# A change to a kernel

A Trainium2 kernel in raw Bass for eight cores. Each change is traced through the code before it is run; then its result is given, and at the end why.

## The inputs

From the reference program:

~~~python
D_MODEL = 1024
BATCH = 1
SEQ = 2048
DEPTH = 1
MIX_WIDTH = D_MODEL
HGRN_WIDTH = D_MODEL // 2
HGRN_EXPAND = 128
HGRN_HEADS = HGRN_WIDTH // HGRN_EXPAND
HGRN_DV = HGRN_WIDTH // HGRN_HEADS
HGRN_CHUNK = 64
FOX_WIDTH = MIX_WIDTH - HGRN_WIDTH
FOX_HEAD_DIM = 64
FOX_HEADS = FOX_WIDTH // FOX_HEAD_DIM
Q_BLOCK = 128
D_FF = 4 * D_MODEL
NORM_EPS = 1e-6
SPLIT_SIZES = (HGRN_WIDTH, HGRN_WIDTH, HGRN_WIDTH, HGRN_WIDTH,
               FOX_WIDTH, FOX_WIDTH, FOX_WIDTH, FOX_HEADS)
IN_COLS = sum(SPLIT_SIZES)
SPLIT_POINTS = tuple(int(v) for v in np.cumsum(SPLIT_SIZES)[:-1])
kernel_name = "hymba_hgrn2_fox_hybrid"
_drawn_inputs = setup_inputs
def setup_inputs(seed: int = 0) -> dict:
    key = jax.random.key(seed)
    ks = jax.random.split(key, 12)
    f32 = jnp.float32
    x = jax.random.normal(ks[0], (BATCH, SEQ, D_MODEL), f32)
    lower_bounds = 0.1 * jax.random.normal(ks[1], (DEPTH, HGRN_WIDTH), f32)
    norm1_w = 1.0 + 0.02 * jax.random.normal(ks[2], (DEPTH, D_MODEL), f32)
    w_in = jax.random.normal(ks[3], (DEPTH, D_MODEL, IN_COLS), f32) * D_MODEL ** -0.5
    fox_f_bias = jax.random.uniform(ks[4], (DEPTH, FOX_HEADS), f32, minval=0.0, maxval=3.0)
    q_norm_w = 1.0 + 0.02 * jax.random.normal(ks[5], (DEPTH, FOX_HEAD_DIM), f32)
    k_norm_w = 1.0 + 0.02 * jax.random.normal(ks[6], (DEPTH, FOX_HEAD_DIM), f32)
    hgrn_norm_w = 1.0 + 0.02 * jax.random.normal(ks[7], (DEPTH, HGRN_DV), f32)
    w_out = jax.random.normal(ks[8], (DEPTH, MIX_WIDTH, D_MODEL), f32) * MIX_WIDTH ** -0.5
    norm2_w = 1.0 + 0.02 * jax.random.normal(ks[9], (DEPTH, D_MODEL), f32)
    w_up = jax.random.normal(ks[10], (DEPTH, D_MODEL, D_FF), f32) * D_MODEL ** -0.5
    w_down = jax.random.normal(ks[11], (DEPTH, D_FF, D_MODEL), f32) * D_FF ** -0.5
    return {"x": x, "lower_bounds": lower_bounds, "norm1_w": norm1_w, "w_in": w_in,
            "fox_f_bias": fox_f_bias, "q_norm_w": q_norm_w, "k_norm_w": k_norm_w,
            "hgrn_norm_w": hgrn_norm_w, "w_out": w_out, "norm2_w": norm2_w,
            "w_up": w_up, "w_down": w_down}
def setup_inputs(seed=0):
    import zlib
    import numpy as np
    out = dict(_drawn_inputs(seed))
    spreads = {}
    factors = {'q_norm_w': 8.0, 'k_norm_w': 8.0, 'hgrn_norm_w': 6.681, 'norm2_w': 3.372}
    for name, (base, spread) in spreads.items():
        noise = np.random.default_rng([zlib.crc32(name.encode()), seed]).standard_normal(out[name].shape)
        drawn = base * np.exp(spread * noise) if base else spread * noise
        out[name] = __import__('jax').numpy.asarray(drawn.astype(out[name].dtype))
    for name, factor in factors.items():
        out[name] = (out[name] * factor).astype(out[name].dtype)
    return out
~~~

## The kernel

This version passes the check below. Parts that the changes do not touch are left out, as marked.

~~~python
from contextlib import ExitStack
import concourse.bass as bass
from concourse import mybir
F32 = mybir.dt.float32
F32R = mybir.dt.float32r
ALU = mybir.AluOpType
ACT = mybir.ActivationFunctionType
AX = mybir.AxisListType
CORES = 8
P = 128
BANK = 512
S = 2048
DM = 1024
DT = DM // P
TT = S // P
OWN = TT // CORES
EARLIER = TT - OWN
HH = 4
FH = 8
FD = 64
# ... lines 21 to 25 left out
LV = 7
# ... lines 27 to 31 left out
FC = DFF // BANK
# ... lines 33 to 45 left out
SLOT = [g % 2 if g <= HF else (g + 1) % 2 if g <= OUT1 else (2, 1, 0)[(g - UP[0]) % 3] for g in range(GROUPS)]
BEFORE = [max((b for b in range(g) if SLOT[b] == SLOT[g]), default=None) for g in range(GROUPS)]
LAST = TT - 2
JOBS = [(g, n) for g in (HQ, HG, FQ, HF0, FK, FV) for n in range(OWN)] + [(g, n) for n in range(OWN, LAST) for g in (FK, FV)]
JOBS += [(g, n) for g in (FK, FV) for n in range(LAST, TT)] + [(HI, n) for n in range(OWN)]
# ... lines 51 to 55 left out
VALUE_COLS = slice(0, BANK // 2), slice(BANK // 2, BANK + FH)
VALUE_BANKS = [(5, 6) if n in (1, TT - 1) else (1, 2) for n in range(TT)]
def accumulators(g, n):
    if g == FV:
        return VALUE_BANKS[n]
    return (FIRST_BANK[g] + n if n < OWN else 7 if n == TT - 1 else 0,)
# ... lines 62 to 67 stand in the diff
PIECES = len(ROWS)
BOTH = PARTS
ROW_AT = [0, S - (BETWEEN + 1) * P]
SMALL = {"lb": BANK, "qk_w": 2 * FD, "hgrn_w": P, "f_bias": FH, "ff": DT * FH, "pad": FH * TT}
SMALL_AT = {name: sum(list(SMALL.values())[:i]) for i, name in enumerate(SMALL)}
def three_pass(nc, out, l_hi, l_lo, r_hi, r_lo, first, last):
    nc.tensor.matmul(out, l_hi, r_hi, start=first, stop=False)
    nc.tensor.matmul(out, l_hi, r_lo, start=False, stop=False)
    return nc.tensor.matmul(out, l_lo, r_hi, start=False, stop=last)
def bcast(row, n):
    return bass.AP(tensor=row.tensor, offset=row.offset, ap=[[0, P], [1, n]])
class Arena:
    def __init__(self, nc, base):
        self.nc, self.next, self.places, self.next_late = nc, (base + 31) // 32 * 32, {}, LATE
    def late(self, name, shape, dt=F32):
        assert self.next_late == LATE or self.next <= LATE
        size = 4
        for n in shape[1:]:
            size *= n
        at, self.next_late = self.next_late, self.next_late + size
        return self.nc.alloc_sbuf_tensor_at(name, shape, dt, offset=at)
# ... lines 89 to 97 left out
class Shared:
    def __init__(self, nc, ctx):
        def sb(name, shape, dt=F32):
            return ctx.enter_context(nc.sbuf_tensor(name, shape, dt))
        def sem(name):
            return ctx.enter_context(nc.semaphore(name))
        self.ident, self.ident_r = sb("ident", [P, P]), sb("ident_r", [P, P], F32R)
        self.later, self.later_r = sb("later", [P, P]), sb("later_r", [P, P], F32R)
        self.ones = sb("ones", [P, P])
        self.carry_r = sb("carry_r", [P, P], F32R)
        self.beyond, self.beyond_r = sb("beyond", [P, P]), sb("beyond_r", [P, P], F32R)
        self.neg_half = sb("neg_half", [P, FH])
        self.eps_fd, self.eps_p, self.eps_dm = (sb(n, [P, cols]) for n, cols in (("eps_fd", FH), ("eps_p", HH), ("eps_dm", 1)))
        self.small, self.one_less = sb("small", [P, sum(SMALL.values())]), sb("one_less", [P, BANK])
        self.lb, self.hgrn_w, self.f_bias = (self.packed(n) for n in ("lb", "hgrn_w", "f_bias"))
        self.qk_w = self.packed("qk_w").rearrange("p (two e) -> p two e", two=2)
        self.ff = self.packed("ff").rearrange("p (d h) -> p d h", d=DT)
        self.pad = self.packed("pad")
        self.w1 = sb("w1", [P, DT])
        raw = sb("raw", [P, PAIRS, 2, BANK])
        self.raw = [raw[:, k] for k in range(PAIRS)]
        self.w_hi = [sb(f"w_hi{k}", [P, DT, cols], F32R) for k, cols in enumerate((BANK, BANK + FH))]
        self.w_lo = [sb(f"w_lo{k}", [P, DT, cols], F32R) for k, cols in enumerate((BANK, BANK + FH))]
        self.rstd = sb("rstd", [P, TT])
        self.g_own, self.v_own, self.fox = (sb(n, [P, OWN, BANK]) for n in ("g_own", "v_own", "fox"))
        self.within, self.q_decayed = sb("within", [P, HH, OWN, P]), sb("q_decayed", [P, HH, OWN * P])
        self.kv, self.decay = sb("kv", [P, HH, P]), sb("decay", [P, HH])
        self.s0, self.s1 = sb("s0", [P, HH, P]), sb("s1", [P, HH, P])
        self.banks = ctx.enter_context(nc.psum_tensor("banks", [P, 8, BANK], F32))
        self.w1_in, self.w1_ready = sem("w1_in"), sem("w1_ready")
        self.first_w_in, self.first_w_hi = sem("first_w_in"), sem("first_w_hi")
        self.raw_in = [sem(f"raw_in{k}") for k in range(SLOTS)]
        (self.w_hi_done, self.w_lo_done, self.acc_ready, self.f_ready, self.i_ready, self.o_ready, self.up_ready,
         self.down_ready, self.small_in, self.pool_made, self.dve_made, self.cum_stored, self.acc_free) = (sem(n) for n in (
             "w_hi_done", "w_lo_done", "acc_ready", "f_ready", "i_ready", "o_ready", "up_ready", "down_ready",
             "small_in", "pool_made", "dve_made", "cum_stored", "acc_free"))
        self.turn_stored, self.v_stored = ([sem(f"{n}_stored{k}") for k in range(2)] for n in ("turn", "v"))
# ... lines 135 to 159 left out
        use = RAW_USES[slot].index((g, k))
# ... lines 161 to 185 left out
def cut_lo(nc, dve, c, g, pairs=range(PAIRS)):
    for k in pairs:
# ... lines 188 to 193 left out
        for j in range(2):
            d = 2 * k + j
            m = nc.vector.scalar_tensor_tensor(c.w_lo[SLOT[g]][:, d, 0:BANK], raw[:, j], c.w1[:, d:d + 1],
                                               c.w_hi[SLOT[g]][:, d, 0:BANK].bitcast(F32), ALU.mult, ALU.subtract)
        m.then_inc(c.w_lo_done, 1)
class Tiles:
    def __init__(self, nc, ctx, arena, x, x_own):
        def sem(name):
            return ctx.enter_context(nc.semaphore("x_" + name))
        self.nc, self.x, self.x_own = nc, x, x_own
        self.raw = arena.put("x_raw", [P, 2, DT, P])
        self.raw_own = arena.put("x_raw_own", [P, PAIRS, OWN, 2, P], over="x_raw")
        self.hi, self.lo = arena.put("x_hi", [P, 2, DT, P], F32R), arena.put("x_lo", [P, 2, DT, P], F32R)
        self.first_in, self.x_in = ([sem(f"{n}{k}") for k in range(count)] for n, count in (("first_in", PAIRS), ("in", 2)))
        self.hi_done, self.lo_done = (sem(n) for n in ("hi_done", "lo_done"))
# ... lines 209 to 238 left out
    def product(self, pe, c, out, g, m, first_use, ds=range(DT)):
        for d in ds:
# ... lines 241 to 243 left out
            if not first_use:
                last = three_pass(self.nc, out, x_hi, x_lo, w_hi, w_lo, d == 0, d == DT - 1)
# ... lines 246 to 252 left out
            if d % 2 == 1:
                c.wait_lo(pe, g, d // 2)
                for e in (d - 1, d):
                    last = self.nc.tensor.matmul(out, self.hi[:, m % 2, e, :], c.w_lo[SLOT[g]][:, e, 0:BANK], start=False,
                                                 stop=e == DT - 1)
        return last
    def product_halves(self, pe, c, outs, g, m, first_use, ds=range(DT)):
        for d in ds:
            self.wait_cut(pe, m, d, ds)
            if first_use and d % 2 == 0:
                c.wait_hi(pe, g, d // 2)
                c.wait_lo(pe, g, d // 2)
            for out, cols in zip(outs, VALUE_COLS):
                last = three_pass(self.nc, out, self.hi[:, m % 2, d, :], self.lo[:, m % 2, d, :], c.w_hi[SLOT[g]][:, d, cols],
                                  c.w_lo[SLOT[g]][:, d, cols], d == 0, d == DT - 1)
        return last
# ... lines 269 to 280 stand in the diff
        self.q_tok, self.f_tok = (arena.put("r_" + n, [P, OWN, BANK], over="r_e", skip=skip)
                                  for n, skip in (("q_tok", 0), ("f_tok", 4 * OWN * BANK)))
# ... lines 283 to 289 stand in the diff
             "mask_step", "blank", "kept", "turned", "turn_out", "lnf_done", "b_done", "eb_done", "d_done", "e_done", "ql_done",
             "k_done", "kl_done", "decay_done", "a_ready", "masked_done", "a_done", "kdt_ready", "kdt_done", "kv_ready", "kv_done"))
# ... lines 292 to 297 stand in the diff
        self.c.wait_lo(pool, RINGED, PAIRS - 1)
        self.nc.gpsimd.memset(self.ql[:], 0.0).then_inc(self.blank, 1)
        self.nc.gpsimd.memset(self.kl[:], 0.0).then_inc(self.blank, 1)
        pool.wait_ge(self.blank, 2)
    def masks(self, pool):
# ... lines 303 to 309 stand in the diff
                                    channel_multiplier=1).then_inc(self.mask_step, 1)
            step += 1
            pool.wait_ge(self.mask_step, step)
# ... lines 313 to 319 stand in the diff
        pool.wait_ge(self.kept, 1)
        nc.gpsimd.memset(self.keep[:].rearrange("p (n w) -> p n w", w=P)[:, :, 0:1], 0.0).then_inc(self.kept, 1)
    def turn_tokens(self, pe, j):
        src = (self.q_tok, self.f_tok)[j // OWN][:, j % OWN]
        pe.wait_ge(self.turn_out, j)
        for h in range(HH):
            m = self.nc.tensor.transpose(self.small_ps[:, h * P:(h + 1) * P], src[:, h * P:(h + 1) * P], self.c.ident[:])
        m.then_inc(self.turned, 1)
    def copy_turned(self, act, j):
        act.wait_ge(self.turned, j + 1)
        dst = (self.q, self.f)[j // OWN][:, :, OWN - 1 - j % OWN, :]
        self.nc.scalar.copy(dst, self.small_ps[:].rearrange("p (h t) -> p h t", h=HH)).then_inc(self.turn_out, 1)
    def act_logs(self, act, h):
        act.wait_ge(self.turn_out, 2 * OWN)
        act.wait_ge(self.b_done, h)
        self.nc.scalar.activation(self.lnf[:], self.flat(self.f, h), ACT.Ln).then_inc(self.lnf_done, 1)
    def act_exponents(self, act, h, levels):
        for lvl in levels:
            act.wait_ge(self.d_done, 8 * h + lvl + 1)
            if lvl < LV:
                ev = self.halves(self.e[:, lvl, :], lvl)
                self.nc.scalar.activation(ev[:, :, 1, :], ev[:, :, 1, :], ACT.Exp)
                self.nc.scalar.activation(ev[:, :, 0, :], ev[:, :, 0, :], ACT.Exp, scale=-1.0).then_inc(self.e_done, 1)
            else:
                self.nc.scalar.activation(self.e[:, LV, :], self.e[:, LV, :], ACT.Exp, scale=-1.0).then_inc(self.e_done, 1)
# ... lines 345 to 349 left out
    def act_key(self, act, h):
        act.wait_ge(self.kdt_ready, h + 1)
        self.nc.scalar.copy(self.kdt[:, h, :], self.small_ps[:, 0:P]).then_inc(self.kdt_done, 1)
    def dve_sums(self, dve, h):
        dve.wait_ge(self.lnf_done, h + 1)
        dve.wait_ge(self.eb_done, h)
        if h == 0:
            dve.wait_ge(self.kept, 2)
        self.nc.vector.tensor_tensor_scan(self.b[:], self.keep[:], self.lnf[:], 0.0, ALU.mult, ALU.add).then_inc(self.b_done, 1)
# ... lines 359 to 364 stand in the diff
        for lvl in levels:
            w2 = 128 >> lvl if lvl < LV else P
            bv = self.b[:].rearrange("p (n w) -> p n w", w=w2)
            at = w2 // 2 - 1 if lvl < LV else P - 1
            self.nc.vector.tensor_tensor(self.e[:, lvl, :].rearrange("p (n w) -> p n w", w=w2), bv,
                                         bv[:, :, at:at + 1].broadcast_to([P, self.WIDTH // w2, w2]), ALU.subtract).then_inc(self.d_done, 1)
    def dve_queries(self, dve, h, levels):
        if h == 0 and levels[0] == 0:
            dve.wait_ge(self.blank, 2)
# ... lines 374 to 380 stand in the diff
                dst, src, by = self.c.q_decayed[:, h, :], self.flat(self.q, h), self.eb[:]
# ... lines 382 to 396 stand in the diff
    def pool_keys(self, pool, h, levels):
        pool.wait_ge(self.k_done, h + 1)
        for lvl in levels:
            pool.wait_ge(self.e_done, 8 * h + lvl + 1)
            if lvl < LV:
                pool.wait_ge(self.a_ready, OWN * h)
                dst, src, by = (self.halves(ap, lvl)[:, :, 0, :] for ap in (self.kl[:, lvl, :], self.k[:], self.e[:, lvl, :]))
            else:
                pool.wait_ge(self.kdt_ready, h)
                dst, src, by = self.kd[:], self.k[:], self.e[:, LV, :]
            self.nc.gpsimd.tensor_tensor(dst, src, by, ALU.mult).then_inc(self.kl_done, 1)
    def pe_levels(self, pe, h, chunk):
        n, t = OWN * h + chunk, slice(chunk * P, (chunk + 1) * P)
        pe.wait_ge(self.ql_done, 8 * h + 8)
# ... lines 411 to 418 stand in the diff
    def pe_states(self, pe):
        pe.wait_ge(self.kdt_done, HH)
        for h in range(HH):
            head = slice(h * P, (h + 1) * P)
            m = self.nc.tensor.matmul(self.small_ps[:, head], self.kdt[:, h, :], self.c.v_own[:, OWN - 1, head], start=True, stop=True)
        m.then_inc(self.kv_ready, 1)
class HeadKeys:
    def __init__(self, nc, ctx, arena, q_in, k_in):
        self.q_in, self.k_in = q_in, k_in
        self.kst, self.q = arena.put("kst", [P, S], F32R), arena.put("q", [P, 2, OWN * P], F32R)
        self.kst_loaded, self.q_loaded = ctx.enter_context(nc.semaphore("kst_loaded")), ctx.enter_context(nc.semaphore("q_loaded"))
    def load_queries(self, sp, h):
        pair, dims = h // 2, slice(h % 2 * FD, (h % 2 + 1) * FD)
        src = self.q_in.rearrange("(part pair) p t -> pair p part t", part=2)[pair][dims]
        for half in range(2):
            sp.dma_start(self.q[half * FD:(half + 1) * FD].bitcast(F32), src).then_inc(self.q_loaded, 16)
# ... lines 435 to 438 left out
                         self.k_in[part * FH // 2 + pair][dims, cols]).then_inc(self.kst_loaded, 16)
def first_pass(nc, c, ctx, block, tiles, arena, head_keys, inp, q_out, k_out, v_out, cum_out):
    def sb(name, shape, dt=F32):
        return arena.put("p_" + name, shape, dt)
    def sem(name):
# ... lines 444 to 456 stand in the diff
    v_stage, cb_t = sb("v_stage", [P, 2, BANK]), sb("cb_t", [P, P])
    sig = sb("sig", [P, OWN, BANK])
    work, normed, turned, qss, qrs = (arena.late("p_" + n, shape, dt) for n, shape, dt in (
        ("work", [P, BANK], F32), ("normed", [P, 2, BANK], F32), ("turned", [P, 2, FH, P], F32R),
        ("qss", [P, FH], F32), ("qrs", [P, FH], F32)))
    ff_hi, ff_ready, lb_step, lb_act = (sem(n) for n in ("ff_hi", "ff_ready", "lb_step", "lb_act"))
    x_squared, ss_step, rstd_done = (sem(n) for n in ("x_squared", "ss_step", "rstd_done"))
    x_tok_in = [sem(f"x_tok_in{k}") for k in range(OWN + 1)]
    squared, sig_done, f_step, weighed, head_sums, head_rstd, normed_done, turn_hi = (sem(n) for n in (
        "squared_heads", "sig_done", "f_step", "weighed", "head_sums", "head_rstd", "normed_done", "turn_hi"))
    turn_ready, turn_out, g_step, gate_read = (sem(n) for n in ("turn_ready", "turn_out", "g_step", "gate_read"))
    gl_dve, gl_act, gl_pe = (sem(n) for n in ("gl_dve", "gl_act", "gl_pe"))
# ... lines 469 to 472 left out
    def part_of(n):
        h, part = divmod(n - OWN, 3)
        return (h, part) if h < HH else (None, None)
    @block.sync
    def _(sp):
# ... lines 478 to 514 left out
        for n in range(OWN, LAST):
# ... lines 516 to 520 left out
        store_turn(TURNS + LAST - 1)
        tiles.load(sp, TT + 1)
        sp.wait_ge(within.a_done, OWN * HH)
# ... lines 524 to 528 left out
        store_turn(TURNS + LAST)
        tiles.load(sp, SECOND)
        load_group(sp, c, inp["weights"], HF, (2, 3))
        store_v(LAST)
# ... lines 533 to 538 left out
    def _(pool):
        def constants():
            made = c.pool_made
            nc.gpsimd.memset(c.ident[:], 0.0).then_inc(made, 1)
            nc.gpsimd.memset(c.later[:], 1.0).then_inc(made, 1)
            nc.gpsimd.memset(c.beyond[:], 0.0).then_inc(made, 1)
            nc.gpsimd.memset(c.ones[:], 1.0).then_inc(made, 1)
# ... lines 546 to 549 left out
            nc.gpsimd.memset(keep[:], 1.0).then_inc(made, 1)
            pool.wait_ge(made, 9)
            nc.gpsimd.affine_select(out=c.ident[:], in_=c.ident[:], compare_op=ALU.not_equal, fill=1.0, base=0,
# ... lines 553 to 557 left out
            nc.gpsimd.memset(keep[:, :, 0:1], 0.0).then_inc(made, 1)
            pool.wait_ge(made, 13)
        def token_rstd(n):
            pool.wait_ge(x_squared, n + 1)
            nc.gpsimd.tensor_tensor(ss[:, n:n + 1], ss[:, n:n + 1], c.eps_dm[:], ALU.add).then_inc(ss_step, 1)
            pool.wait_ge(ss_step, n + 1)
            nc.gpsimd.tensor_tensor(c.rstd[:, n:n + 1], ss[:, n:n + 1], c.neg_half[:, 0:1], ALU.pow).then_inc(rstd_done, 1)
        def rstd_of_heads(g, n):
            i = norm_index(g, n)
            pool.wait_ge(head_sums, i + 1)
            pool.wait_ge(normed_done, i)
            nc.gpsimd.tensor_tensor(qrs[:], qss[:], c.eps_fd[:], ALU.add).then_inc(head_rstd, 1)
            pool.wait_ge(head_rstd, 3 * i + 1)
            nc.gpsimd.tensor_tensor(qrs[:], qrs[:], c.neg_half[:], ALU.pow).then_inc(head_rstd, 1)
            pool.wait_ge(head_rstd, 3 * i + 2)
            nc.gpsimd.tensor_tensor(qrs[:], qrs[:], c.rstd[:, n:n + 1].broadcast_to([P, FH]), ALU.mult).then_inc(head_rstd, 1)
        constants()
        for n in range(OWN):
            token_rstd(n)
        within.keeps(pool)
        for n in range(OWN):
            rstd_of_heads(FQ, n)
        rstd_of_heads(FK, 0)
        within.blank_levels(pool)
        rstd_of_heads(FK, 1)
        token_rstd(OWN)
        for n in range(OWN, TT):
            h, part = part_of(n)
            if part in (0, 1):
                within.pool_keys(pool, h, (within.FIRST, within.SECOND)[part])
            rstd_of_heads(FK, n)
            if n + 1 < TT:
                token_rstd(n + 1)
            if n == OWN + 1:
                within.masks(pool)
    @block.scalar
    def _(act):
        def square_x(n):
            tok = x_tok_1 if n == 1 else x_tok
            act.wait_ge(x_tok_in[min(n, OWN)], 16 * max(1, n - OWN + 1))
            nc.scalar.activation(tok[:], tok[:], ACT.Square, accum_out=ss[:, n:n + 1]).then_inc(x_squared, 1)
        def square_heads(g, n):
            act.wait_ge(rstd_done, n + 1)
            act.wait_ge(c.acc_ready, JOB[(g, n)] + 1)
# ... lines 602 to 608 left out
        def sigmoid(g, n, dst, done, count):
            act.wait_ge(rstd_done, n + 1)
            act.wait_ge(c.acc_ready, JOB[(g, n)] + 1)
            nc.scalar.activation(dst, acc[JOB[(g, n)]], ACT.Sigmoid, scale=c.rstd[:, n:n + 1]).then_inc(done, 1)
# ... lines 613 to 637 left out
        within.copy_turned(act, 0)
# ... lines 639 to 642 left out
        within.copy_turned(act, 1)
# ... lines 644 to 646 left out
        for n in range(OWN):
            act.wait_ge(c.acc_free, JOB[(HF0, n)])
            sigmoid(HF0, n, within.f_tok[:, n], c.acc_free, n)
# ... lines 650 to 657 left out
        within.copy_turned(act, OWN)
        within.copy_turned(act, OWN + 1)
        within.act_logs(act, 0)
# ... lines 661 to 687 left out
        act.wait_ge(gl_pe, 2)
        nc.scalar.copy(cb_t[:], misc[:, P:2 * P]).then_inc(gl_act, 1)
    @block.vector
    def _(dve):
# ... lines 692 to 696 left out
        def recurrence_query(n):
            nc.vector.tensor_scalar(within.q_tok[:, n], bank(HQ, n), c.rstd[:, n:n + 1], float(P) ** -0.5, ALU.mult,
                                    ALU.mult).then_inc(c.acc_free, 1)
        def output_gate(n):
            src = bank(HG, n)
            dve.wait_ge(sig_done, n + 1)
            nc.vector.scalar_tensor_tensor(c.g_own[:, n], src, c.rstd[:, n:n + 1], sig[:, n], ALU.mult, ALU.mult).then_inc(c.acc_free, 1)
            dve.wait_ge(c.acc_free, JOB[(HG, n)] + 1 + 1)
            by_head = c.g_own[:, n].rearrange("p (h e) -> p h e", h=HH)
            nc.vector.tensor_tensor(by_head, by_head, c.hgrn_w[:].unsqueeze(1).broadcast_to([P, HH, P]), ALU.mult).then_inc(g_step, 1)
        def forget(n):
            dst = within.f_tok[:, n]
            dve.wait_ge(c.acc_free, JOB[(HF0, n)] + 1)
            nc.vector.tensor_tensor(dst, dst, c.one_less[:], ALU.mult).then_inc(f_step, 1)
            dve.wait_ge(f_step, 2 * n + 1)
            nc.vector.tensor_tensor(dst, dst, c.lb[:], ALU.add).then_inc(f_step, 1)
        def inputs(n):
            nc.vector.tensor_scalar(c.v_own[:, n], bank(HI, n), c.rstd[:, n:n + 1], None, ALU.mult).then_inc(c.acc_free, 1)
        def weigh_heads(g, n):
            i, w = norm_index(g, n), int(g == FK)
            src = bank(g, n)
# ... lines 718 to 720 left out
            nc.vector.tensor_tensor(heads(normed[:, i % 2]), heads(src), c.qk_w[:, w:w + 1, :].broadcast_to([P, FH, FD]),
                                    ALU.mult).then_inc(c.acc_free, 1)
        def sum_squares(g, n):
# ... lines 724 to 726 left out
            nc.vector.tensor_reduce(qss[:], heads(work[:]), AX.X, ALU.add).then_inc(head_sums, 1)
        def norm_heads(g, n):
# ... lines 729 to 731 left out
            nc.vector.tensor_tensor(heads(normed[:, i % 2]), heads(normed[:, i % 2]), qrs[:].unsqueeze(2).broadcast_to([P, FH, FD]),
                                    ALU.mult).then_inc(normed_done, 1)
# ... lines 734 to 737 left out
        def value(n):
# ... lines 739 to 741 left out
            nc.vector.tensor_scalar(gate[:, :, PLACE[n]], c.banks[:, second, BANK // 2:BANK // 2 + FH], c.rstd[:, n:n + 1], None, ALU.mult).then_inc(gate_read, 1)
            if n >= 2:
                dve.wait_ge(c.v_stored[n % 2], 16 * (n // 2))
            nc.vector.tensor_scalar(v_stage[:, n % 2].rearrange("p (two e) -> p two e", two=2),
                                    c.banks[:, first:second + 1, 0:BANK // 2], c.rstd[:, n:n + 1], None,
                                    ALU.mult).then_inc(c.acc_free, 1)
        def gate_biased():
            dve.wait_ge(gate_read, TT)
            nc.vector.tensor_tensor(gate[:], gate[:], c.f_bias[:].unsqueeze(2).broadcast_to([P, FH, TT]), ALU.add).then_inc(gl_dve, 1)
        def gate_sums():
# ... lines 752 to 756 left out
            flat = [ap[:].rearrange("p h n -> p (h n)") for ap in (sums_in, keep, gate)]
            nc.vector.tensor_tensor_scan(flat[0], flat[1], flat[2], 0.0, ALU.mult, ALU.add).then_inc(gl_dve, 1)
            dve.wait_ge(gl_dve, 4)
            nc.vector.tensor_tensor(sums_ex[:], sums_in[:], gate[:], ALU.subtract).then_inc(gl_dve, 1)
        def gate_padded():
            dve.wait_ge(gl_pe, 1)
            nc.vector.tensor_tensor(cb[:], c.pad, misc[:, 0:P], ALU.subtract).then_inc(gl_dve, 1)
# ... lines 764 to 766 left out
        def lower_bounds_left():
            dve.wait_ge(lb_step, 2)
            nc.vector.tensor_tensor(c.one_less[:], c.one_less[:], c.lb[:], ALU.mult).then_inc(lb_step, 1)
# ... lines 770 to 772 left out
            nc.vector.tensor_scalar(c.one_less[:], c.lb[:], -1.0, 1.0, ALU.mult, ALU.add).then_inc(lb_step, 1)
            dve.wait_ge(lb_step, 5)
        dve.wait_ge(c.w1_in, 16)
        nc.vector.tensor_scalar(c.w1[:], c.w1[:], float(DM) ** 0.5, None, ALU.mult).then_inc(c.w1_ready, 1)
# ... lines 777 to 782 left out
        for dst, src in ((c.ident_r, c.ident), (c.later_r, c.later), (c.beyond_r, c.beyond)):
            nc.vector.tensor_copy(dst[:], src[:]).then_inc(c.dve_made, 1)
        nc.vector.tensor_copy(c.carry_r[:], c.later[:]).then_inc(c.dve_made, 1)
        dve.wait_ge(c.dve_made, 4)
        nc.vector.tensor_copy(c.carry_r[0:1, :], c.ones[0:1, :]).then_inc(c.dve_made, 1)
        cut_lo(nc, dve, c, FQ)
        dve.wait_ge(c.small_in, 16)
        nc.vector.tensor_scalar(c.qk_w[:, 0, :], c.qk_w[:, 0, :], -1.0, None, ALU.mult).then_inc(c.dve_made, 1)
        nc.vector.tensor_scalar(c.qk_w[:, 1, :], c.qk_w[:, 1, :], float(FD) ** 0.5, None, ALU.mult).then_inc(c.dve_made, 1)
        nc.vector.tensor_scalar(c.hgrn_w[:], c.hgrn_w[:], float(P) ** 0.5, None, ALU.mult).then_inc(c.dve_made, 1)
        nc.vector.tensor_tensor(c.one_less[:], c.lb[:], c.lb[:], ALU.subtract).then_inc(lb_step, 1)
        nc.vector.tensor_tensor(c.ff, c.ff, c.w1[:].unsqueeze(2).broadcast_to([P, DT, FH]), ALU.mult).then_inc(c.dve_made, 1)
# ... lines 795 to 831 left out
        for n in range(OWN, TT):
            h, part = part_of(n)
            if part == 0:
                within.dve_sums(dve, h)
            if part in (0, 1):
                within.dve_differences(dve, h, (within.FIRST, within.SECOND)[part])
# ... lines 838 to 841 left out
            if part in (0, 1):
                within.dve_queries(dve, h, (within.FIRST, within.SECOND)[part])
            done = (h, 0) if part == 2 else ((n - OWN) // 3 - 1, 1) if n >= OWN + 3 and (n - OWN) % 3 == 0 else None
            if done:
                within.dve_masked(dve, *done)
# ... lines 847 to 850 left out
            if done:
                within.dve_within(dve, *done)
            if n < LAST:
# ... lines 854 to 856 left out
        value(LAST)
        low_turn(TURNS + TT - 1)
        value(TT - 1)
        gate_biased()
        tiles.cut_lo(dve, TT + 1)
        gate_sums()
        cut_lo(nc, dve, c, HF, (0,))
        inputs(0)
# ... lines 865 to 870 stand in the diff
        within.dve_states(dve)
    @block.tensor
    def _(pe):
        def job(g, n, ds=range(DT)):
            j = JOB[(g, n)]
            if ds[0] == 0 and LEFT[j] is not None:
                pe.wait_ge(c.acc_free, LEFT[j] + 1)
            if g == FV:
                m = tiles.product_halves(pe, c, [c.banks[:, bank, 0:cols.stop - cols.start] for bank, cols in zip(VALUE_BANKS[n], VALUE_COLS)],
# ... lines 880 to 884 left out
        def turn(r):
            pe.wait_ge(normed_done, r + 1)
            if r >= 2:
                pe.wait_ge(turn_out, r - 1)
            for pair in range(PAIRS):
                at = slice(pair * P, (pair + 1) * P)
                m = nc.tensor.transpose(turn_ps[:, r % 2, at], normed[:, r % 2, at], c.ident[:])
            m.then_inc(turn_ready, 1)
        def gate_products():
# ... lines 894 to 899 stand in the diff
        for g, k in PAIR_ORDER[:PAIRS * (FK + 1)]:
            for n in range(OWN):
                job(g, n, range(2 * k, 2 * k + 2))
            if (g, k) == (FQ, 2):
                pe.wait_ge(c.pool_made, 13)
                pe.wait_ge(c.acc_free, JOB[(HQ, 0)] + 1)
                within.turn_tokens(pe, 0)
            elif (g, k) == (HF0, 1):
                pe.wait_ge(c.acc_free, JOB[(HQ, 1)] + 1)
                within.turn_tokens(pe, 1)
# ... lines 910 to 918 left out
        within.turn_tokens(pe, OWN)
        job(FV, 1, range(DT // 2, DT))
        pe.wait_ge(f_step, 4)
        within.turn_tokens(pe, OWN + 1)
        for n in range(OWN, LAST):
# ... lines 924 to 926 left out
            if part == 2:
                within.pe_levels(pe, h, 0)
                within.pe_key(pe, h)
            job(FV, n)
            if part == 2:
                within.pe_levels(pe, h, 1)
        for n in range(LAST, TT):
            if n == TT - 1:
                pe.wait_ge(within.kdt_done, HH)
            job(FK, n)
            turn(TURNS + n - 1)
        job(FV, LAST)
        pe.wait_ge(within.masked_done, OWN * HH)
# ... lines 940 to 947 left out
        tiles.product(pe, c, c.banks[:, 0], HF, SECOND, True, range(DT // 4))
        pe.wait_ge(gl_dve, 6)
        nc.tensor.transpose(misc[:, P:2 * P], cb[:], c.ident[:]).then_inc(gl_pe, 1)
        tiles.product(pe, c, c.banks[:, 0], HF, SECOND, True, range(DT // 4, DT // 2))
        pe.wait_ge(c.acc_free, len(JOBS))
        within.pe_states(pe)
ST_RING = 3
STEPS = 2 * FH
MIXES = [[(t, d) for d in (4, 5, 6)] for t in (0, 1)] + [[(t, d) for d in range(4)] for t in (1, 0)] + [[(0, 7), (1, 7)]]
# ... lines 957 to 962 left out
def second_pass(nc, c, ctx, block, tiles, arena, head_keys, inp, v_in, cum_in, out):
    def sb(name, shape, dt=F32, over=None, skip=0):
        return arena.put("a_" + name, shape, dt, over=over and "a_" + over, skip=skip)
    def sem(name):
        return ctx.enter_context(nc.semaphore("a_" + name))
# ... lines 968 to 997 left out
    sig_done, f_step, f_done, key_done, ln_done, lnf_hi_done, lnf_lo_done, e_ready, e_done, kd_done, state_done, v_done = (
        sem(n) for n in ("sig_done", "f_step", "f_done", "key_done", "ln_done", "lnf_hi_done", "lnf_lo_done", "e_ready",
                         "e_done", "kd_done", "state_done", "v_done"))
    (cb_loaded, v_loaded, v_hi, v_cut, s_ready, scored, p_ready, t_ready, t_hi, t_lo, pv_done, o_copied,
     fold_ready, folded, recip_done, fin) = (sem(n) for n in (
         "cb_loaded", "v_loaded", "v_hi", "v_cut", "s_ready", "scored", "p_ready", "t_ready",
         "t_hi", "t_lo", "pv_done", "o_copied", "fold_ready", "folded", "recip_done", "fin"))
    first_done, carried, total_ready, total_read, newer_read = (sem(n) for n in (
        "first_done", "carried", "total_ready", "total_read", "newer_read"))
    (s0_done, s1_done, rec_ready, rec_squared, rec_summed, rec_root, mixed, mt_ready, mt_hi_done, mt_lo_done, x_in, w2_in, added,
     weighed, squared, rstd_step, h_ready, ht_hi_done, ht_lo_done, relu_done, sq_done, u_hi_done, u_lo_done, down_last, out_ready,
     out_stored) = (sem(n) for n in (
# ... lines 1010 to 1026 left out
    def _(sp):
# ... lines 1028 to 1031 left out
        def load_values(pair):
            if pair >= 1:
                sp.wait_ge(v_cut, 2 * pair)
            src = v_in[:, :, 2 * FD * pair:2 * FD * (pair + 1)].rearrange("t p (two e) -> p t two e", two=2)
            sp.dma_start(v_raw[:], src).then_inc(v_loaded, 16)
# ... lines 1037 to 1068 left out
    def _(pool):
# ... lines 1070 to 1077 left out
        def decayed_key(s):
            if 0 <= s < EARLIER:
                pool.wait_ge(e_done, s + 1)
                pool.wait_ge(key_done, s + 1)
                nc.gpsimd.tensor_tensor(kd[:], key[:, s % 2], kd[:], ALU.mult).then_inc(kd_done, 1)
# ... lines 1083 to 1086 left out
        def head_roots(i):
            pool.wait_ge(rec_summed, i + 1)
            nc.gpsimd.tensor_tensor(rec_rstd[:, i], rec_ss[:, i], c.eps_p[:], ALU.add).then_inc(rec_root, 1)
            pool.wait_ge(rec_root, 2 * i + 1)
            nc.gpsimd.tensor_tensor(rec_rstd[:, i], rec_rstd[:, i], c.neg_half[:, 0:HH], ALU.pow).then_inc(rec_root, 1)
# ... lines 1092 to 1105 left out
    def _(act):
# ... lines 1107 to 1124 left out
        def total_of_between():
            act.wait_ge(total_ready, 1)
            nc.scalar.activation(between[:], e_ps[:, 0:HH], ACT.Exp).then_inc(total_read, 1)
# ... lines 1128 to 1151 left out
        def high_mix(j):
            act.wait_ge(mt_ready, j + 1)
            act.wait_ge(c.i_ready, EARLIER)
            src = ring("mix", 0, j)[:, 0:len(MIXES[j]) * P].rearrange("p (n t) -> p n t", t=P)
            nc.scalar.copy(mix_block(mt_hi, j), src).then_inc(mt_hi_done, 1)
# ... lines 1157 to 1256 left out
    def _(dve):
        def forget(s):
            if s < EARLIER:
                dve.wait_ge(sig_done, s + 1)
                nc.vector.tensor_tensor(f[:], f[:], c.one_less[:], ALU.mult).then_inc(f_step, 1)
                dve.wait_ge(f_step, s + 1)
                nc.vector.tensor_tensor(f[:], f[:], c.lb[:], ALU.add).then_inc(f_done, 1)
# ... lines 1264 to 1266 left out
                nc.vector.tensor_scalar(key[:, s % 2], f[:], -1.0, 1.0, ALU.mult, ALU.add).then_inc(key_done, 1)
        def inputs(s):
            if s < EARLIER:
# ... lines 1270 to 1272 left out
                nc.vector.tensor_scalar(v[:, s % 2], acc[1][:], c.rstd[:, OWN + s:OWN + s + 1], None, ALU.mult).then_inc(v_done, 1)
# ... lines 1274 to 1294 left out
        def finish(h):
# ... lines 1296 to 1299 left out
            dst = c.fox[:, :, h * FD:(h + 1) * FD]
            nc.vector.tensor_copy(dst, two[:, :, 0]).then_inc(folded, 1)
            dve.wait_ge(folded, 2 * h + 1)
            nc.vector.tensor_tensor(dst, dst, two[:, :, 1], ALU.add).then_inc(folded, 1)
            dve.wait_ge(recip_done, h + 1)
            dve.wait_ge(folded, 2 * h + 2)
            nc.vector.tensor_tensor(dst, dst, recip[:, h, :].unsqueeze(2).broadcast_to([P, OWN, FD]), ALU.mult).then_inc(fin, 1)
        def low_mix(j):
            dve.wait_ge(mt_hi_done, j + 1)
            src = ring("mix", 0, j)[:, 0:len(MIXES[j]) * P].rearrange("p (n t) -> p n t", t=P)
            nc.vector.tensor_tensor(mix_block(mt_lo, j), src, mix_block(mt_hi, j).bitcast(F32), ALU.subtract).then_inc(mt_lo_done, 1)
# ... lines 1311 to 1314 left out
        def carry_total(s):
            if 1 <= s < EARLIER:
# ... lines 1317 to 1319 left out
                if s == BETWEEN:
                    nc.vector.tensor_tensor(so_far, e_ps[0:1, :], so_far, ALU.add).then_inc(carried, 1)
                else:
                    dve.wait_ge(ln_done, s + 1)
                    nc.vector.tensor_tensor(lnf[0:1, :], e_ps[0:1, :], so_far, ALU.add).then_inc(carried, 1)
        def newer_state():
            dve.wait_ge(s0_done, 1)
            for h in range(HH):
                nc.vector.scalar_tensor_tensor(c.kv[:, h, :], c.s0[:, h, :], c.decay[:, h:h + 1], c.kv[:, h, :], ALU.mult,
                                               ALU.add).then_inc(s1_done, 1)
            dve.wait_ge(s1_done, HH)
            dve.wait_ge(total_read, 1)
            for h in range(HH):
                nc.vector.scalar_tensor_tensor(c.s1[:, h, :], c.kv[:, h, :], between[:, h:h + 1], c.s1[:, h, :], ALU.mult,
                                               ALU.add).then_inc(s1_done, 1)
        def sum_heads(i):
            dve.wait_ge(rec_squared, i + 1)
            nc.vector.tensor_reduce(rec_ss[:, i], junk[:].rearrange("p (h e) -> p h e", h=HH), AX.X, ALU.add).then_inc(rec_summed, 1)
        def gated(i):
# ... lines 1339 to 1341 left out
            for h in range(HH):
                head = slice(h * P, (h + 1) * P)
                nc.vector.scalar_tensor_tensor(mix[:, t, head], rec_ps[t][:, head], rec_rstd[:, i, h:h + 1], c.g_own[:, t, head],
                                               ALU.mult, ALU.mult).then_inc(mixed, 1)
        def add(j):
# ... lines 1347 to 1349 left out
            nc.vector.tensor_tensor(y[:, t, cols(k)], x[:, t, cols(k)], out_ps[t, k][:], ALU.add).then_inc(added, 1)
            dve.wait_ge(added, j + 1)
            dve.wait_ge(w2_in, 16)
            nc.vector.tensor_tensor(yw[:, t, cols(k)], y[:, t, cols(k)], w2[:, cols(k)], ALU.mult).then_inc(weighed, 1)
# ... lines 1354 to 1359 left out
        def roots():
            dve.wait_ge(squared, len(QUARTERS))
            nc.vector.tensor_tensor(rstd_sq[:], ss[:, :, 0], ss[:, :, 1], ALU.add).then_inc(rstd_step, 1)
            dve.wait_ge(rstd_step, 1)
            nc.vector.tensor_scalar(rstd_sq[:], rstd_sq[:], 1.0 / DM, EPS, ALU.mult, ALU.add).then_inc(rstd_step, 1)
            dve.wait_ge(rstd_step, 2)
            nc.vector.reciprocal(rstd_sq[:], rstd_sq[:]).then_inc(rstd_step, 1)
        def hidden(b):
            dve.wait_ge(relu_done, b + 1)
            nc.vector.tensor_tensor(relu[:, b % 2, :], relu[:, b % 2, :], relu[:, b % 2, :], ALU.mult).then_inc(sq_done, 1)
# ... lines 1370 to 1456 left out
        for j, (t, k) in enumerate(QUARTERS):
            dve.wait_ge(down_last, j + 1)
            nc.vector.scalar_tensor_tensor(y[:, t, cols(k)], out_ps[t, k][:], rstd_sq[:, t:t + 1], y[:, t, cols(k)], ALU.mult,
                                           ALU.add).then_inc(out_ready, 1)
    @block.tensor
    def _(pe):
# ... lines 1463 to 1552 left out
        def recurrence(i):
# ... lines 1554 to 1557 left out
            else:
                pe.wait_ge(s1_done, 2 * HH)
# ... lines 1560 to 1566 left out
        def turn_mix(j):
            bank_free(("mix", 0, j))
            if 2 <= j < 4:
                pe.wait_ge(mixed, HH * (j - 1))
            else:
                pe.wait_ge(fin, 6 if j < 2 else FH)
            for i, (t, d) in enumerate(MIXES[j]):
                src = mix[:, t, d * P:(d + 1) * P] if d < HH else c.fox[:, t, (d - HH) * P:(d - HH + 1) * P]
                m = nc.tensor.transpose(ring("mix", 0, j)[:, i * P:(i + 1) * P], src, c.ident[:])
            m.then_inc(mt_ready, 1)
        def project(t, k, *ds):
            g = OUT0 + k
            if ds[0] == HH:
                if k == 0:
                    pe.wait_ge(v_done if t else sig_done, EARLIER)
                else:
                    pe.wait_ge(mixed, HH * (OWN - t))
# ... lines 1584 to 1618 left out
        def down(f_group):
            g = DOWN[f_group]
            last = f_group == FC - 1
# ... lines 1622 to 1733 left out
def build(nc, inp, out):
    with ExitStack() as ctx:
# ... lines 1736 to 1740 left out
        arena = Arena(nc, nc.sbuf_base)
# ... lines 1742 to 1746 left out
        arena.next = after_tiles
        first_pass(nc, c, ctx, block, tiles, arena, head_keys, inp, q, k, v, cum.rearrange("h (n t) -> (h n) t", t=P))
        arena.next = after_keys
# ... lines 1750 to 1764 left out
def kernel(x, lower_bounds, norm1_w, w_in, fox_f_bias, q_norm_w, k_norm_w, hgrn_norm_w, w_out, norm2_w, w_up, w_down):
# ... lines 1766 to 1778 left out
    for core in range(CORES):
        newest = core + CORES
# ... lines 1781 to 1801 left out
~~~

## The check

Each version is built for the chip and then run in the instruction-level simulator with its race detector on. The run must end, and the outputs must be finite and agree with the reference within bounds. A version can fail by a data race, a semaphore race, a deadlock, NaN or inf, wrong values, a read of memory that it has not written, or a refusal by the build. The simulator fills memory that was never written with NaN and refuses most reads of bytes that still belong to an earlier tile.

## Change 1, to the kernel above

~~~diff
--- before.py
+++ after.py
@@ -62,6 +62,7 @@
 ACC = [accumulators(g, n) for g, n in JOBS]
 LEFT = [max((i for i in range(j) if set(ACC[i]) & set(ACC[j])), default=None) for j in range(len(JOBS))]
 PARTS = S // BANK
+LAST_AT = 2 * P
 WARMING = 24
 PLACE = [0, BETWEEN + 1, *range(1, BETWEEN + 1), *range(BETWEEN + 2, TT)]
 ROWS = [(0, part) for part in range(PARTS)] + [(1, part) for part in range(PARTS // 2, PARTS)]
@@ -269,12 +270,14 @@
 class WithinOwn:
     WIDTH = OWN * P
     FIRST, SECOND = range(4), range(4, LV + 1)
-    def __init__(self, nc, c, ctx, arena, level_ps, small_ps, kdt):
+    MASKED = range(1, LV)
+    def __init__(self, nc, c, ctx, arena, level_ps, small_ps, last_ps, kdt, last):
         def sem(name):
             return ctx.enter_context(nc.semaphore("r_" + name))
         def sb(name, shape):
             return arena.put("r_" + name, shape)
-        self.nc, self.c, self.level_ps, self.small_ps, self.kdt = nc, c, level_ps, small_ps, kdt
+        self.nc, self.c, self.level_ps, self.small_ps, self.last_ps, self.kdt, self.last = nc, c, level_ps, small_ps, last_ps, kdt, last
+        self.last_done, self.last_ready = sem("last_done"), sem("last_ready")
         self.q, self.f = sb("q", [P, HH, OWN, P]), sb("f", [P, HH, OWN, P])
         self.lnf, self.b, self.eb, self.k, self.kd = (sb(n, [P, self.WIDTH]) for n in ("lnf", "b", "eb", "k", "kd"))
         self.e, self.ql, self.kl = (sb(n, [P, levels, self.WIDTH]) for n, levels in (("e", LV + 1), ("ql", LV), ("kl", LV)))
@@ -283,7 +286,7 @@
         spare = arena.put("r_spare", [P, EXTRA, 2, BANK], over="r_ql")
         assert 4 * EXTRA * 2 * BANK <= 2 * 4 * LV * self.WIDTH
         c.raw += [spare[:, k] for k in range(EXTRA)]
-        self.keep, self.mask, self.masked = sb("keep", [P, self.WIDTH]), sb("mask", [P, LV + 1, P]), sb("masked", [P, LV + 1, P])
+        self.keep, self.mask, self.masked = sb("keep", [P, self.WIDTH]), sb("mask", [P, LV, P]), sb("masked", [P, LV, P])
         (self.mask_step, self.blank, self.kept, self.turned, self.turn_out, self.lnf_done, self.b_done, self.eb_done, self.d_done, self.e_done,
          self.ql_done, self.k_done, self.kl_done, self.decay_done, self.a_ready, self.masked_done, self.a_done, self.kdt_ready,
          self.kdt_done, self.kv_ready, self.kv_done) = (sem(n) for n in (
@@ -292,6 +295,9 @@
     def halves(self, ap, lvl):
         w = 64 >> lvl
         return ap.rearrange("p (n two w) -> p n two w", two=2, w=w)
+    def from_middle(self, ap, lvl):
+        w = 64 >> lvl
+        return ap.rearrange("p (n w) -> p n w", w=2 * w)[:, :, w - 1:2 * w]
     def flat(self, ap, h):
         return ap[:, h].rearrange("p c t -> p (c t)")
     def blank_levels(self, pool):
@@ -303,7 +309,7 @@
         nc, step = self.nc, 1
         nc.gpsimd.memset(self.mask[:], 1.0).then_inc(self.mask_step, 1)
         pool.wait_ge(self.mask_step, 1)
-        for lvl in range(1, LV):
+        for lvl in self.MASKED:
             w2 = 128 >> lvl
             m = self.mask[:, lvl, :].rearrange("p (n w) -> p n w", w=w2)
             nc.gpsimd.affine_select(out=m, in_=m, compare_op=ALU.is_ge, fill=0.0, base=0, pattern=[[-w2, P // w2], [0, w2]],
@@ -313,7 +319,6 @@
             nc.gpsimd.affine_select(out=m, in_=m, compare_op=ALU.is_ge, fill=0.0, base=w2 - 1, pattern=[[w2, P // w2], [0, w2]],
                                     channel_multiplier=-1).then_inc(self.mask_step, 1)
             step += 1
-        nc.gpsimd.tensor_copy(self.mask[:, LV, :], self.c.ident[:]).then_inc(self.mask_step, 1)
     def keeps(self, pool):
         nc = self.nc
         nc.gpsimd.memset(self.keep[:], 1.0).then_inc(self.kept, 1)
@@ -359,6 +364,8 @@
         dve.wait_ge(self.kl_done, 8 * h)
         dve.wait_ge(self.a_ready, OWN * h)
         self.nc.vector.tensor_scalar(self.k[:], self.flat(self.f, h), -1.0, 1.0, ALU.mult, ALU.add).then_inc(self.k_done, 1)
+        dve.wait_ge(self.k_done, h + 1)
+        self.dve_last_product(h)
         dve.wait_ge(self.b_done, h + 1)
     def dve_differences(self, dve, h, levels):
         dve.wait_ge(self.ql_done, 8 * h)
@@ -374,7 +381,7 @@
         for lvl in levels:
             if lvl < LV:
                 dve.wait_ge(self.e_done, 8 * h + lvl + 1)
-                dst, src, by = (self.halves(ap, lvl)[:, :, 1, :] for ap in (self.ql[:, lvl, :], self.flat(self.q, h), self.e[:, lvl, :]))
+                dst, src, by = (self.from_middle(ap, lvl) for ap in (self.ql[:, lvl, :], self.flat(self.q, h), self.e[:, lvl, :]))
             else:
                 dve.wait_ge(self.eb_done, h + 1)
                 self.nc.vector.tensor_copy(self.c.decay[:, h:h + 1], self.eb[:, P - 1:P]).then_inc(self.decay_done, 1)
@@ -382,15 +389,24 @@
             self.nc.vector.tensor_tensor(dst, src, by, ALU.mult).then_inc(self.ql_done, 1)
     def dve_masked(self, dve, h, chunk):
         n = OWN * h + chunk
-        dve.wait_ge(self.mask_step, 2 * LV)
+        dve.wait_ge(self.mask_step, 1 + 2 * len(self.MASKED))
         dve.wait_ge(self.a_ready, n + 1)
         dve.wait_ge(self.a_done, n)
-        self.nc.vector.tensor_tensor(self.masked[:], self.level_ps[:], self.mask[:], ALU.mult).then_inc(self.masked_done, 1)
+        self.nc.vector.tensor_tensor(self.masked[:], self.level_ps[:, 0:LV], self.mask[:], ALU.mult).then_inc(self.masked_done, 1)
     def dve_within(self, dve, h, chunk):
         n = OWN * h + chunk
         dve.wait_ge(self.masked_done, n + 1)
         self.nc.vector.tensor_reduce(self.c.within[:, h, chunk, :], self.masked[:].rearrange("p l t -> p t l"), AX.X,
                                      ALU.add).then_inc(self.a_done, 1)
+    def dve_last_product(self, h):
+        newest = (ap.rearrange("p (c t) -> p c t", t=P)[:, :, P - 1] for ap in (self.k[:], self.flat(self.q, h)))
+        self.nc.vector.tensor_tensor(self.last[:, h], *newest, ALU.mult).then_inc(self.last_done, 1)
+    def dve_last(self, dve):
+        dve.wait_ge(self.last_ready, 1)
+        dve.wait_ge(self.a_done, OWN * HH)
+        dst = self.c.within[:, :, :, P - 1]
+        self.nc.vector.scalar_tensor_tensor(dst, self.last_ps.rearrange("p (h c) -> p h c", h=HH), self.c.ident[:, P - 1:P], dst,
+                                            ALU.mult, ALU.add)
     def dve_states(self, dve):
         dve.wait_ge(self.kv_ready, 1)
         self.nc.vector.tensor_copy(self.c.kv[:].rearrange("p h e -> p (h e)"), self.small_ps[:]).then_inc(self.kv_done, 1)
@@ -411,8 +427,12 @@
         pe.wait_ge(self.kl_done, 8 * h + 8)
         pe.wait_ge(self.masked_done, n)
         for lvl in range(LV):
-            self.nc.tensor.matmul(self.level_ps[:, lvl, :], self.kl[:, lvl, t], self.ql[:, lvl, t], start=True, stop=True)
-        self.nc.tensor.matmul(self.level_ps[:, LV, :], self.k[:, t], self.q[:, h, chunk, :], start=True, stop=True).then_inc(self.a_ready, 1)
+            m = self.nc.tensor.matmul(self.level_ps[:, lvl, :], self.kl[:, lvl, t], self.ql[:, lvl, t], start=True, stop=True)
+        m.then_inc(self.a_ready, 1)
+    def pe_last(self, pe):
+        pe.wait_ge(self.last_done, HH)
+        self.nc.tensor.matmul(self.last_ps, self.c.ones[:], self.last[:].rearrange("p h c -> p (h c)"), start=True,
+                              stop=True).then_inc(self.last_ready, 1)
     def pe_key(self, pe, h):
         pe.wait_ge(self.kdt_done, h)
         self.nc.tensor.transpose(self.small_ps[:, 0:P], self.kd[:, 0:P], self.c.ident[:]).then_inc(self.kdt_ready, 1)
@@ -444,13 +464,14 @@
         return ctx.enter_context(nc.semaphore("p_" + name))
     level_ps, small_ps = c.banks[:, 5:7].rearrange("p b (l t) -> p (b l) t", t=P), c.banks[:, 7]
     kdt = arena.late("p_kdt", [P, HH, P])
-    within = WithinOwn(nc, c, ctx, arena, level_ps, small_ps, kdt)
+    misc = c.banks[:, VALUE_BANKS[LAST][1]]
+    within = WithinOwn(nc, c, ctx, arena, level_ps, small_ps, misc[:, LAST_AT:LAST_AT + HH * OWN], kdt,
+                       arena.late("p_last", [P, HH, OWN]))
     ff_hi_at, ff_lo_at = (w[SLOT[FV]][:, :, BANK:BANK + FH] for w in (c.w_hi, c.w_lo))
     x_tok, ss = sb("x_tok", [P, DM]), sb("ss", [P, TT])
     x_tok_1 = arena.put("p_x_tok_1", [P, DM], over="r_f_tok")
     acc = [c.banks[:, banks[0]] for banks in ACC]
     turn_ps = c.banks[:, 3:5]
-    misc = c.banks[:, VALUE_BANKS[LAST][1]]
     gate, soft, sums_in, sums_ex = (sb(n, [P, FH, TT]) for n in ("gate", "soft", "sums_in", "sums_ex"))
     keep = sb("keep", [P, FH, TT])
     cb = sb("cb", [P, P])
@@ -865,6 +886,7 @@
         cut_lo(nc, dve, c, HF, (1,))
         tiles.cut_lo(dve, SECOND)
         gate_padded()
+        within.dve_last(dve)
         cut_lo(nc, dve, c, HF, (2,))
         inputs(1)
         cut_lo(nc, dve, c, HF, (3,))
@@ -894,6 +916,7 @@
             pe.wait_ge(gl_dve, 5)
             nc.tensor.matmul(misc[:, 0:P], c.later[:], gate[:].rearrange("p h n -> p (h n)"), start=True, stop=False)
             nc.tensor.matmul(misc[:, 0:P], c.ones[:], sums_ex[:].rearrange("p h n -> p (h n)"), start=False, stop=True).then_inc(gl_pe, 1)
+            within.pe_last(pe)
         pe.wait_ge(c.pool_made, 4)
         for _ in range(WARMING):
             nc.tensor.matmul(turn_ps[:, 0, 0:P], c.ones[:], c.ones[:], start=True, stop=True)
~~~

### Trace

1. Hunks in order.
- `LAST_AT = 2 * P` is column 256 inside a PSUM bank.
- `WithinOwn` gains `last_ps`, `last` and the semaphores `last_done` and `last_ready`.
- `mask` and `masked` shrink from 8 to 7 planes.
- `from_middle` selects columns `w - 1:2 * w` of every block of 2w.
- The `masks` loop range is renamed, and the identity copy into plane LV goes.
- `dve_sums` waits on `k_done` and issues `dve_last_product`.
- `dve_queries` uses `from_middle` for all three operands.
- `dve_masked` has a new count and reads planes 0:LV.
- `dve_last_product` and `dve_last` are new.
- `pe_levels` loses the k·q matmul; `pe_last` is new.
- `misc` moves up, and `arena.late("p_last", [P, HH, OWN])` is new.
- `dve_last` is called after `gate_padded`; `pe_last` is called at the end of `gate_products`.

2. Does the mask count agree? The memset gives 1 and levels 1 to 6 give two increments each, so 13 in all. The wait is `1 + 2 * len(self.MASKED)` = 13. The former total was 14 = 2·LV, with the identity copy. Nothing waits for 14 any more, so there is no deadlock here.

3. Are the shapes legal? `level_ps` covers banks 5 and 6 as 8 planes of 128, and `[:, 0:LV]` is [P, 7, P], equal to mask and masked. At level 0, w = 64 and `from_middle` gives [P, 2, 65]. At level 6, w = 1, it gives [P, 128, 2]. The three operands match. `last` needs 4·4·2 = 32 bytes per partition; growth is small, while masked and mask shrink. `masked` is reduced over 7 planes, all of them written.

4. Are the new operands ready? `k[:]` is written with `k_done` h+1, and the new wait precedes the product. q was turned before `act_logs`: `act_logs` waits for `turn_out` 2·OWN, but `dve_last_product` runs after `dve.wait_ge(self.lnf_done, h + 1)`, which ACT raises after that wait. So q is complete. `last[:, h]` is [P, 2] and the two inputs are [P, 2]. `last_done` reaches 4 after h = 3, which `pe_last` requires. Every `last` element is written before it is read.

5. Is `a_ready` still complete? It hangs on the level-6 matmul. The Trainium skill (TensorE page) says matmuls start and complete in program order, so all seven planes have landed. The old reader of `k` on PE is gone; the remaining reader on Pool is guarded by `kl_done` 8h in `dve_sums`.

6. What do the new query columns add? At level lvl, `e` is b minus b at w−1, so at column w−1 its exponential is 1. Keys in columns 0..w−1 hold k·exp(b_mid − b_j).
- t = 0 at level 6 (w = 1) is column 0 and meets key 0: the diagonal, once.
- t = 1 at level 5 (w = 2) is column 1 and meets keys 0 and 1. At level 6, t = 1 is column 1 of the block, already in the old second half, and meets key 0 again.
- t = 63 at level 0 meets keys 0..63. Level 1 adds keys 0..31, level 2 adds keys 32..47, and so on to level 6 with key 62.

So keys 0..62 are counted twice for t = 63.

7. Could the mask remove the duplicate? The two selects keep key p with w2·n ≤ p ≤ w2·n + w2 − 1, which is only block membership, and level 0 stays all ones. Key 0, query 1 survives at levels 5 and 6. Nothing in `kl` zeroes it either, since keys are written for the whole first half. For t = 127, no level has it at column w−1, and `dve_last` adds only its diagonal, through `ident[:, 127]`. That column is right. The odd queries below 127 are wrong: finite, with doubled off-diagonal terms. This is a certain value fault.

8. Now the new PSUM accesses. `VALUE_BANKS[14]` is (1, 2), so `misc` is bank 2. `misc[:, 0:P]` holds the gate sums, `misc[:, P:2P]` the transpose, and 256:264 holds `last_ps`. The bytes are disjoint but the bank is the same, on all partitions. The `start=True` of `pe_last` clears bits, not data, and the gate group is already closed, so the accumulation stays correct.

9. Is `pe_last` ordered against `gate_padded`? PE issues the second gate matmul with `.then_inc(gl_pe, 1)` and then `within.pe_last(pe)`, whose only wait is `last_done` ≥ 4, met long before. DVE passes `dve.wait_ge(gl_pe, 1)` and reads `misc[:, 0:P]`. That semaphore is raised by the matmul before `pe_last`. No edge puts `pe_last` before the read, and none puts the read before `pe_last`. A PE write and a DVE read of bank 2 are therefore unordered. DVE has `cut_lo` work in front, which may keep them apart in time, but that is not an order.

10. What of `dve_last`? It waits for `last_ready` 1 and `a_done` 8, then reads `last_ps` in bank 2. It stands directly behind `gate_padded`, whose increment of `gl_dve` releases `pe.wait_ge(gl_dve, 6)` and then `nc.tensor.transpose(misc[:, P:2 * P], ...)`. PE writes bank 2 while DVE may be reading it. Nothing makes the transpose wait for `dve_last`, which increments no semaphore. After the transpose, `nc.scalar.copy(cb_t[:], misc[:, P:2 * P])` on ACT waits only for `gl_pe` 2, so it too can meet the DVE read.

11. Does a skill page excuse disjoint columns? The Trainium skill (PSUM page) says two engines on one bank and quadrant collide even at different addresses, reads included, and that a guard must go by bank. So step 8's disjoint bytes do not help. The transpose's wait is met just as `dve_last` starts, and nothing orders the two.

12. Is the reader of `c.within` ordered after `dve_last`? It has no increment. `dve_states` follows on the same queue with `kv_done`, but the consumers of `within` lie in left-out lines, so nothing is concluded here. The operand `last_ps` is the sole PSUM input of that instruction; `dst` and `ident` are SBUF and legal.

13. Weighing: two independent faults stand. The doubled scores of step 6 would be seen only when outputs are compared. The unordered bank 2 accesses of steps 9 and 10 occur during the first pass and would be met by a detector first, provided it judges by bank. The forecast is a data race as a PSUM bank conflict, with wrong values the next candidate.

Verdict before the run: it fails with a data race (chance of passing: 3 in 100).

### Result

The version failed with a data race.

~~~text
PsumBankConflict: PSUM bank conflict (core 0): DVE READ(banks) and the earlier PE WRITE(banks) both use PSUM bank 2, partitions 0-31, and nothing orders them: the earlier instruction is PE instruction #1555 and engine DVE is only synchronized with PE instructions through #1554.
Prior Instruction I-3689 :  PE Matmult wait:S[r_last_done]>=4 out=[dt.float32@banks_set+1280:[[4096, 128], [1, 8]]] in=[dt.float32@p_last_57_set:[[8, 128], [1, 8]], dt.float32@ones_set:[[128, 128], [1, 128]]] start_tensor_calc=True stop_tensor_calc=True tile_size=(128, 128) tile_position=(0, 0)  update:S[r_last_ready]++1
Current Instruction I-1870 : DVE TensorTensor wait:S[p_gl_pe]>=1 out=[dt.float32@p_cb_82_set:[[128, 128], [1, 128]]] in=[dt.float32@small_set+840:[[968, 128], [1, 128]], dt.float32@banks_set+1024:[[4096, 128], [1, 128]]] op=AluOpType.subtract  update:S[p_gl_dve]++1
~~~

## Trying a fix

Step 9 found it: #1555 is the `pe_last` matmul, and `gate_padded`, waiting on `p_gl_pe`, covers PE only through #1554. Running `dve_last` first, with its `last_ready` wait, orders this and step 10's transpose. Steps 6 and 7's duplicates need a mask cut at level 0 too.

~~~diff
--- before.py
+++ after.py
@@ -271,5 +271,5 @@
     WIDTH = OWN * P
     FIRST, SECOND = range(4), range(4, LV + 1)
-    MASKED = range(1, LV)
+    MASKED = range(LV)
     def __init__(self, nc, c, ctx, arena, level_ps, small_ps, last_ps, kdt, last):
         def sem(name):
@@ -319,4 +319,10 @@
             nc.gpsimd.affine_select(out=m, in_=m, compare_op=ALU.is_ge, fill=0.0, base=w2 - 1, pattern=[[w2, P // w2], [0, w2]],
                                     channel_multiplier=-1).then_inc(self.mask_step, 1)
+            step += 1
+            pool.wait_ge(self.mask_step, step)
+            w = w2 // 2
+            first = m[:, :, 0:w]
+            nc.gpsimd.affine_select(out=first, in_=first, compare_op=ALU.is_ge, fill=0.0, base=1 - w, pattern=[[-w2, P // w2], [0, w]],
+                                    channel_multiplier=1).then_inc(self.mask_step, 1)
             step += 1
     def keeps(self, pool):
@@ -390,5 +396,5 @@
     def dve_masked(self, dve, h, chunk):
         n = OWN * h + chunk
-        dve.wait_ge(self.mask_step, 1 + 2 * len(self.MASKED))
+        dve.wait_ge(self.mask_step, 1 + 3 * len(self.MASKED))
         dve.wait_ge(self.a_ready, n + 1)
         dve.wait_ge(self.a_done, n)
@@ -886,6 +892,6 @@
         cut_lo(nc, dve, c, HF, (1,))
         tiles.cut_lo(dve, SECOND)
+        within.dve_last(dve)
         gate_padded()
-        within.dve_last(dve)
         cut_lo(nc, dve, c, HF, (2,))
         inputs(1)
~~~

`last_ready` covers the gate matmuls and `pe_last`; `gl_dve` 6 now follows both DVE reads and holds the transpose. The third select leaves only key w−1 of the block at query column w−1, since later keys in `kl` are zero; each diagonal below 127 counts once. The mask count becomes 1 + 3·7 = 22. The risks are a selection pattern with a dimension of one and left-out readers of `within`. Both look small, so a pass is likely. Chance of passing: 85 in 100.

The patched version passed the check.

The run confirms that no conflict is reported and that outputs agree, though the patched version was not run on a chip. The patch cures both faults and keeps the change's aims. No hunk was tested alone. It gives up only letting `gate_padded` go ahead of `pe_last` and `dve_last`, and it adds a third mask selection at every level, with the first two now run at level 0 as well. No left-out line was guessed at; the forecast named unseen readers of `within` as a risk.

## Why change 1 failed

Two engines that touch one PSUM bank and quadrant must be ordered, whatever columns they use. The Trainium skill (PSUM page) gives that rule, and the detector applies it. Before the change, `gl_pe` followed the last PE write ahead of the read in `gate_padded`, and `gl_dve` held the transpose behind that read.

The runs do not show the second fault apart. Its rule: over all levels after the mask, together with what `dve_last` adds, each query must get its own key and every earlier key of the chunk exactly once. A pair may pass the mask at more than one level where `kl` or `ql` is zero. The old second-half queries never met their own key, which the `k`·`q` product supplied.

On a chip an overlap would raise `PSUM_COLLISION` and damage data. Whether the named pair would overlap in time is not run.

The trace in hindsight. Step 9 decided it, and step 11 supplied the bank rule; the message settles step 13's condition that the detector judges by bank. Step 10's pair is named by no message, but it follows from the same rule, and the patched version orders it as well.

Steps 6 and 7 recount correctly. No run shows the doubled scores, because the failing run stopped at the conflict and the patched version removes both. There the third selection leaves, in a block's first half of query columns, only keys from the middle one on, and `kl` is zero beyond it. Step 12 concluded nothing because its deciding lines were left out.

To carry over. When a matmul is added to a PSUM bank already in use, at other columns, check that it is ordered against every access, read or write, of another engine to the same bank and quadrant, and that the read of its result is ordered against the other engines' accesses in the same way. When query columns are added to a level, recount which keys the other levels already give them.
